# A change to a kernel

A Trainium2 kernel in Tile for eight cores. Each change is traced through the code before it is run; then its result is given, and at the end why.

## The inputs

From the reference program:

~~~python
D_MODEL = 1024
BATCH = 1
SEQ = 1024
DEPTH = 1
CHUNK = 64
EPS = 1e-6
D_MIX = D_MODEL
CONV_K = 4
SSD_HEADS = 8
SSD_HEAD_DIM = 64
SSD_DIM = SSD_HEADS * SSD_HEAD_DIM
SSD_GROUPS = 2
SSD_STATE = 128
SSD_CONV_DIM = SSD_DIM + 2 * SSD_GROUPS * SSD_STATE
ATT_HEADS = 4
ATT_KV_HEADS = 2
ATT_HEAD_DIM = 64
ATT_DIM = ATT_HEADS * ATT_HEAD_DIM
ATT_KV_DIM = ATT_KV_HEADS * ATT_HEAD_DIM
WINDOW = 128
WIN_CHUNKS = WINDOW // CHUNK
GDN_HEADS = 4
GDN_HEAD_K = 64
GDN_HEAD_V = 64
GDN_KDIM = GDN_HEADS * GDN_HEAD_K
GDN_DIM = GDN_HEADS * GDN_HEAD_V
GDN_CONV_DIM = 2 * GDN_KDIM + GDN_DIM
FF = ((8 * D_MODEL // 3 + 255) // 256) * 256
IN_SIZES = (ATT_DIM, ATT_KV_DIM, ATT_KV_DIM,
            SSD_DIM, SSD_CONV_DIM, SSD_HEADS,
            GDN_CONV_DIM, GDN_DIM, GDN_HEADS, GDN_HEADS)
IN_COLS = sum(IN_SIZES)
kernel_name = "hybrid_ssd_swa_gdn_sandwich_block"
_drawn_inputs = setup_float32
def setup_float32(seed: int = 0) -> dict:
    key = jax.random.key(0)
    ks = jax.random.split(key, 24)
    L = DEPTH
    def nrm(k, shape, scale):
        return jax.random.normal(k, shape, jnp.float32) * scale
    def gain(k, shape):
        return 1.0 + 0.05 * jax.random.normal(k, shape, jnp.float32)
    def dt_bias_init(k, shape):
        u = jax.random.uniform(k, shape, jnp.float32, math.log(1e-3), math.log(1e-1))
        dtv = jnp.exp(u)
        return dtv + jnp.log(-jnp.expm1(-dtv))
    def a_log_init(k, shape):
        return jnp.log(jax.random.uniform(k, shape, jnp.float32, 1.0, 16.0))
    return {
        "x": nrm(ks[0], (BATCH, SEQ, D_MODEL), 1.0),
        "pre_mix_norm": gain(ks[1], (L, D_MODEL)),
        "post_mix_norm": gain(ks[2], (L, D_MODEL)),
        "pre_ffn_norm": gain(ks[3], (L, D_MODEL)),
        "post_ffn_norm": gain(ks[4], (L, D_MODEL)),
        "w_in": nrm(ks[5], (L, D_MODEL, IN_COLS), D_MODEL ** -0.5),
        "w_out": nrm(ks[6], (L, D_MIX, D_MODEL), D_MIX ** -0.5),
        "attn_sinks": nrm(ks[7], (L, ATT_HEADS), 0.5),
        "ssd_conv_w": nrm(ks[8], (L, CONV_K, SSD_CONV_DIM), CONV_K ** -0.5),
        "ssd_conv_b": nrm(ks[9], (L, SSD_CONV_DIM), 0.01),
        "ssd_dt_bias": dt_bias_init(ks[10], (L, SSD_HEADS)),
        "ssd_A_log": a_log_init(ks[11], (L, SSD_HEADS)),
        "ssd_D": 1.0 + 0.1 * jax.random.normal(ks[12], (L, SSD_HEADS), jnp.float32),
        "ssd_norm_w": gain(ks[13], (L, SSD_DIM)),
        "gdn_conv_w": nrm(ks[14], (L, CONV_K, GDN_CONV_DIM), CONV_K ** -0.5),
        "gdn_dt_bias": dt_bias_init(ks[15], (L, GDN_HEADS)),
        "gdn_A_log": a_log_init(ks[16], (L, GDN_HEADS)),
        "gdn_norm_w": gain(ks[17], (L, GDN_HEAD_V)),
        "ffn_w_gate": nrm(ks[18], (L, D_MODEL, FF), D_MODEL ** -0.5),
        "ffn_w_up": nrm(ks[19], (L, D_MODEL, FF), D_MODEL ** -0.5),
        "ffn_w_down": nrm(ks[20], (L, FF, D_MODEL), FF ** -0.5),
    }
def setup_float32(seed=0):
    import zlib
    import numpy as np
    out = dict(_drawn_inputs(seed))
    spreads = {}
    factors = {'attn_sinks': 64.0,
     'ssd_conv_b': 5.464,
     'gdn_dt_bias': 34.68,
     'gdn_norm_w': 3.663,
     'gdn_A_log': 8.0}
    for name, (base, spread) in spreads.items():
        noise = np.random.default_rng([zlib.crc32(name.encode()), seed]).standard_normal(out[name].shape)
        drawn = base * np.exp(spread * noise) if base else spread * noise
        out[name] = __import__('jax').numpy.asarray(drawn.astype(out[name].dtype))
    for name, factor in factors.items():
        out[name] = (out[name] * factor).astype(out[name].dtype)
    return out
def setup_inputs():
    return {k: jnp.asarray(v).astype(jnp.bfloat16) for k, v in setup_float32(0).items()}
~~~

## The kernel

This version passes the check below. Parts that the changes do not touch are left out, as marked.

~~~python
import numpy as np
import ml_dtypes
import concourse.bass as bass
import concourse.tile as tile
from concourse import mybir
BF = mybir.dt.bfloat16
F32 = mybir.dt.float32
ACT = mybir.ActivationFunctionType
ALU = mybir.AluOpType
AX = mybir.AxisListType
EPS = 1e-6
NEG = -30000.0
GROUPS = [list(range(8))]
NK = 8
# ... lines 15 to 18 left out
def _tables():
# ... lines 20 to 43 left out
    pct = np.zeros((8, 128, 80), np.float32)
# ... lines 45 to 51 left out
def kernel(tc: tile.TileContext, ins: dict, outs: list) -> None:
# ... lines 53 to 58 left out
    pct_d = nc.inline_tensor(pct_np, name="pct")
    V, S, G, PE = nc.vector, nc.scalar, nc.gpsimd, nc.tensor
    from contextlib import ExitStack
    with ExitStack() as es:
# ... lines 63 to 65 left out
        PSB = {"ps": 4, "gz": 4}
        def ps(shape, dt=F32, tag="ps"):
            cnt[0] += 1
            return PSP.tile(shape, dt, tag=tag, name=f"ps{cnt[0]}", bufs=PSB[tag])
        def T(shape, dt=BF, name=None, tag=None, bufs=1):
            cnt[0] += 1
            return P.tile(shape, dt, name=f"{name or 't'}_{cnt[0]}", tag=tag or name or f"t{cnt[0]}", bufs=bufs)
# ... lines 73 to 75 left out
        win = ins["w_in"][0].rearrange("(k p) c -> p k c", p=128)
        wg1 = slot("wg1")
        g1 = wg1[:, 0:6144].rearrange("p (k c) -> p k c", k=8)
        g1z = wg1[:, 6144:8192].rearrange("p (k c) -> p k c", k=8)
        xo = T([128, 1024], name="xo")
        xp = T([128, 1024], name="xp")
        wba = T([128, NK, 16], name="wba")
        scl = T([128, 36], name="scl")
# ... lines 84 to 89 stand in the diff
        wz = T([128, 512], name="th", bufs=3)
        sp_pid = nc.sync.partition_id()
        nc.sync.dma_start(out=xo[:], in_=x[0, bass.ds(sp_pid * 128, 128), :])
        nc.sync.dma_start(out=xp[:], in_=x[0, bass.ds(((sp_pid + 7) % 8) * 128, 128), :])
# ... lines 94 to 99 stand in the diff
        S.preload_act_table_set("natural_log_exp_and_others")
        nc.sync.dma_start(out=pct[:], in_=pct_d[bass.ds(sp_pid, 1), :, :].rearrange("a p f -> (a p) f"))
        nc.sync.dma_start(out=wba[:, :, 0:8], in_=win[:, :, 3080:3088])
        nc.sync.dma_start(out=wba[:, :, 8:16], in_=win[:, :, 2048:2056])
# ... lines 104 to 110 stand in the diff
        ws1 = slot("ws1")
        s1 = ws1[:, 0:8192].rearrange("p (k c) -> p k c", k=8)
        nc.sync.dma_start(out=s1[:, :, 512:768], in_=win[:, :, 1536:1792])
        nc.sync.dma_start(out=cbr[0:1, :], in_=ins["ssd_conv_b"][:, :])
        nc.sync.dma_start(out=g1[:, :, 0:256], in_=win[:, :, 2056:2312])
        nc.sync.dma_start(out=s1[:, :, 0:512], in_=win[:, :, 1024:1536])
        nc.sync.dma_start(out=s1[:, :, 768:1024], in_=win[:, :, 1792:2048])
        nc.sync.dma_start(out=g1z, in_=win[:, :, 2824:3080])
        V.memset(prb[:], 0.0)
        nc.sync.dma_start(out=scl[:, 28:36], in_=ins["ssd_D"][0, :].partition_broadcast(128))
# ... lines 121 to 128 stand in the diff
        nc.sync.dma_start(out=prb[40:44, :], in_=ins["ssd_norm_w"][0, :].rearrange("(a b) -> a b", b=128))
        nc.sync.dma_start(out=prb[44:45, 0:64], in_=ins["gdn_norm_w"][:, :])
        nc.sync.dma_start(out=prb[44:45, 64:128], in_=ins["gdn_norm_w"][:, :])
        pmb = T([128, 1024], name="pmb")
        nc.sync.dma_start(out=pmb[:], in_=ins["post_mix_norm"][0, :].partition_broadcast(128))
        wo_ = slot("wout")
        wout = wo_[:, 0:8192].rearrange("p (k c) -> p k c", k=8)
        wod = ins["w_out"][0].rearrange("(k p) c -> p k c", p=128)
        for k in range(0, 8, 4):
            nc.sync.dma_start(out=wout[:, k:k + 4, :], in_=wod[:, k:k + 4, :])
        wgd = ins["ffn_w_gate"][0].rearrange("(k p) c -> p k c", p=128)
        wud = ins["ffn_w_up"][0].rearrange("(k p) c -> p k c", p=128)
        wdd = ins["ffn_w_down"][0].rearrange("(k p) c -> p k c", p=128)
# ... lines 142 to 158 left out
        ident = cst[:, 0:128]
# ... lines 160 to 167 left out
        V.memset(hsel[:], 0.0)
        V.memset(hsel[0:64, 0:1], 1.0)
        V.memset(hsel[64:128, 1:2], 1.0)
# ... lines 171 to 177 stand in the diff
            return S.activation(dst, tmp, ACT.Exp, scale=-0.5)
        def warm(pw, n):
            for _ in range(n):
                PE.matmul(pw[:], lhsT=wz[:, 0:128], rhs=wz[:], start=True, stop=True)
        ssq = T([128, 2], F32, name="ssq")
        rst = T([128, 2], F32, name="rst")
        lnv = T([128, 2], F32, name="lnv")
        hTo = T([128, NK, 256], name="hTo")
        dgb = T([128, 7168], name="dg")
        dg = dgb[:].rearrange("p (t c) -> p t c", c=128)
        dgg = dgb[:, 0:3072].rearrange("p (i b c) -> p i b c", i=4, c=128)
        dgs = dgb[:, 3072:7168].rearrange("p (i b c) -> p i b c", i=4, c=128)
        prmT = T([128, 64], F32, name="prmT")
        pw = ps([128, 512], tag="gz")
# ... lines 192 to 198 stand in the diff
        def diag_v(n):
            for _ in range(n):
                i, b = kd.pop(0)
                V.tensor_scalar(dgg[:, i, b, :], identh, pwg[:, i, b:b + 1], None, op0=ALU.mult)
        def diag_p(d, w_, b):
            G.tensor_tensor(d[:, :, b, :], idb, w_[:, :, b:b + 1].to_broadcast([128, 4, 128]), op=ALU.mult)
        kd = [(i, b) for b in (2, 3) for i in range(4)]
# ... lines 206 to 221 stand in the diff
            for k in range(4):
                kk = hf * 4 + k
                PE.matmul(pt[:, k, :], lhsT=xx[:, kk * 128:(kk + 1) * 128], rhs=dr[i][:], start=True, stop=True)
# ... lines 225 to 252 stand in the diff
        neg = T([128, 12], F32, name="neg")
# ... lines 254 to 276 stand in the diff
        da = T([128, 12], F32, name="da")
        V.scalar_tensor_tensor(da[:], sp[:], -1.0, an[:], op0=ALU.mult, op1=ALU.mult)
# ... lines 279 to 282 left out
        def decay_rr(lo):
            r2 = T([128, 2, 4, 128], name="rr", bufs=2)
            for z, eng in ((1, G), (0, V)):
                eng.tensor_tensor(r2[:, z], mle.unsqueeze(1).to_broadcast([128, 4, 128]),
                                  dah[:, z, lo:lo + 4].unsqueeze(2).to_broadcast([128, 4, 128]), op=ALU.mult)
            rrt[lo] = r2
        def decay_pe(lo):
            pe = ps([128, 4, 128])
            PE.matmul(pe[:], lhsT=ident, rhs=negm.unsqueeze(1).to_broadcast([128, 4, 128]), start=True, stop=False)
            for z in range(2):
# ... lines 293 to 299 stand in the diff
        def gconv_e(lo):
            S.copy(gT[:, lo:lo + 2, :], pg[lo][:])
        def gconv_a(lo):
            pc[lo] = ps([128, 2, 128])
            for t in (lo, lo + 1):
                blk = gcol[t] // 128
                for i in range(4):
                    PE.matmul(pc[lo][:, t - lo, :], lhsT=dgg[:, i, blk, :], rhs=gT[:, t, i:i + 128], start=(i == 0), stop=(i == 3))
        def gconv_t(lo):
            th[lo] = T([128, 2, 128], F32, name="th", bufs=3)
            S.activation(th[lo][:], pc[lo][:], ACT.Tanh)
        def gconv_m(lo, dst):
            V.scalar_tensor_tensor(dst, th[lo][:], 1.0, pc[lo][:], op0=ALU.add, op1=ALU.mult)
# ... lines 313 to 332 stand in the diff
        gconv_m(0, gq[:, 0:2, :])
        sq = T([128, 4, 128], name="sq")
        V.tensor_tensor(sq[:, 0:2], gq[:, 0:2], gq[:, 0:2], op=ALU.mult)
        pkk = [ps([128, 2, 128]) for _ in range(2)]
        for hh in range(4):
            o_, t = (hh % 2) * 64, hh // 2
            PE.matmul(pkk[hh % 2][:, t, :], lhsT=gq[o_:o_ + 64, t, :], rhs=gq[o_:o_ + 64, t, :], start=True, stop=True)
        pn = ps([128, 4], tag="gz")
# ... lines 341 to 343 left out
        AN = T([128, 4, 128], name="AN")
        ANr = T([128, 4, 128], F32, name="f2k", bufs=3)
# ... lines 346 to 353 stand in the diff
        V.reciprocal(r2k[:], ns[:, 0:4])
        dneg = T([128, 4], F32, name="dneg")
        V.scalar_tensor_tensor(dneg[:], r2k[:], -1.0, beta[:], op0=ALU.mult, op1=ALU.mult)
        for hh in (0, 2):
            V.tensor_scalar(AN[:, hh, :], ANr[:, hh, :], dneg[:, hh:hh + 1], None, op0=ALU.mult)
        for hh in (1, 3):
            S.activation(AN[:, hh, :], ANr[:, hh, :], ACT.Copy, scale=dneg[:, hh:hh + 1])
        rn = T([128, 8], F32, name="rn")
        mhalf = T([128, 4], F32, name="mhalf")
# ... lines 363 to 369 stand in the diff
        for t_ in TP:
            V.tensor_copy(t_[:, 0:512].rearrange("p (h c) -> p h c", h=4), ident.unsqueeze(1).to_broadcast([128, 4, 128]))
        def bc4(a):
            return a.unsqueeze(2).to_broadcast([128, 4, 64])
        def bc8(a):
            return a.unsqueeze(2).to_broadcast([128, 8, 64])
        sT = T([128, 8, 131], name="sT")
        sxb = T([128, 8, 128], name="sxb")
        sx, sB, sC = sxb[:, 0:4], sxb[:, 4:6], sxb[:, 6:8]
        Es = T([128, 8, 128], name="Es")
# ... lines 380 to 392 left out
        def ps_a(lo, j):
            if j == 0:
                pp[lo] = ps([128, 2, 131])
            t = lo + j
            for k in range(NK):
                PE.matmul(pp[lo][:, j, :], lhsT=s1[:, k, t * 128:t * 128 + 128], rhs=hTo[:, k, 125:256], start=(k == 0), stop=(k == NK - 1))
        def ps_e(lo, eng):
            (S.copy if eng is S else V.tensor_copy)(sT[:, lo:lo + 2, :], pp[lo][:])
        def ps_c(lo):
            sc[lo] = ps([128, 2, 128])
            for j in range(2):
                t = lo + j
                PE.matmul(sc[lo][:, j, :], lhsT=cbr[0:1, t * 128:t * 128 + 128], rhs=hrow[0:1, :], start=True, stop=False)
                for i in range(4):
                    PE.matmul(sc[lo][:, j, :], lhsT=dgs[:, i, t, :], rhs=sT[:, t, i:i + 128], start=False, stop=(i == 3))
        def ps_t(lo):
            th[lo] = T([128, 2, 128], F32, name="th", bufs=3)
            S.activation(th[lo][:], sc[lo][:], ACT.Tanh)
        def ps_m(lo):
            V.scalar_tensor_tensor(sxb[:, lo:lo + 2, :], th[lo][:], 1.0, sc[lo][:], op0=ALU.add, op1=ALU.mult)
        hold = {}
        def st_kv_T():
# ... lines 415 to 418 left out
        def st_kv_e():
            S.copy(kqv[:, 0:8], hold["pkq"][:].rearrange("p t (h d) -> p (t h) d", h=2))
        def st_kv_s():
# ... lines 422 to 425 left out
        def st_kv_g():
# ... lines 427 to 434 left out
            hold["pq"] = ps([128, 2, 128], BF)
# ... lines 436 to 439 left out
        def st_E(lo):
            pE[lo] = decay_pe(lo)
        def st_Ee(lo):
            S.activation(Es[:, lo:lo + 4, :], pE[lo][:], ACT.Exp)
        def st_T(lo):
            if lo == 4:
                hold["ptb"] = ps([128, 2, 128], BF)
                for t in range(2):
                    PE.transpose(hold["ptb"][:, t, :], sB[:, t, :], ident)
            else:
                hold[lo] = ps([128, 2, 128], BF)
                for t in range(2):
                    PE.transpose(hold[lo][:, t, :], sx[:, lo + t, :], ident)
        def st_Te(lo):
            if lo == 4:
                S.copy(Bt[:], hold["ptb"][:])
            else:
                S.copy(xt_[:, lo * 2:lo * 2 + 4, :], hold[lo][:].rearrange("p t (h d) -> p (t h) d", h=2))
        def st_x(lo):
            h = slice(lo * 2, lo * 2 + 4)
            V.tensor_tensor(xdt[:, h, :], xt_[:, h, :], bc4(sp[:, h]), op=ALU.mult)
            V.tensor_tensor(xdec[:, h, :], xdt[:, h, :], bc4(ex[:, 1, h]), op=ALU.mult)
        def st_state():
# ... lines 463 to 465 left out
        def st_state_e():
# ... lines 467 to 469 left out
        def st_ssend():
# ... lines 471 to 474 left out
        szs = T([128, 512], name="szs")
        szg = T([128, 256], name="szg")
        mix = T([128, 1024], name="mix")
        mixT = T([128, NK, 128], name="mixT")
        def z_p(nm, w_, lo, n, ks):
            if ks[0] == 0:
                hold[nm] = ps([128, 512])
            for k in ks:
                PE.matmul(hold[nm][:, 0:n], lhsT=hTo[:, k, 128:256], rhs=w_[:, k, lo:lo + n], start=(k == 0), stop=(k == NK - 1))
        def z_t(nm, n):
            hold[nm + "t"] = T([128, 512], F32, name="f2k", bufs=3)
            S.activation(hold[nm + "t"][:, 0:n], hold[nm][:, 0:n], ACT.Tanh, scale=0.5)
        def z_m(nm, dst, n):
# ... lines 488 to 509 stand in the diff
                if stages:
                    for f in stages.pop(0):
                        f()
# ... lines 513 to 516 left out
        for k in range(7):
            b = 1 << k
            bank = []
            for hf in range(2):
                pz = ps([128, 3, 128], tag="gz")
# ... lines 522 to 554 left out
            fill()
        WU = T([128, 2, 4, 64], name="WU")
        gsend32 = T([128, 192], F32, name="gsend")
        gsend = gsend32[:].bitcast(BF)
        gsM = gsend[:, 0:128].rearrange("p (t d) -> p t d", t=2)
        gsN = gsend32[:, 64:192].rearrange("p (t d) -> p t d", t=2)
        pmn = ps([128, 2, 2, 64], tag="gz")
        for t in range(2):
            pwu = ps([128, 2, 128], tag="gz")
            for c in range(2):
# ... lines 565 to 571 stand in the diff
                PE.matmul(pmn[o_:o_ + 64, t, 0, :], lhsT=WU[:, 0, hh, :], rhs=kdt[:, hh, :], start=True, stop=True)
# ... lines 573 to 579 stand in the diff
            (recv,) = cc.sems
            inc = cc.remote_dma_broadcast_einops(grecv32[:], gsend32[:], remote_sem=recv, repeat="R p f -> S p R f")
            cc.wait_inc(recv, inc, acquire=[grecv32[:]])
# ... lines 583 to 635 stand in the diff
            for k in range(NK):
                PE.matmul(pv[:, t, :], lhsT=hTo[:, k, t * 128:(t + 1) * 128], rhs=a1[:, k, 384:512], start=(k == 0), stop=(k == NK - 1))
# ... lines 638 to 640 left out
        for g in range(2):
            p_ = ps([128, 2, 256])
            PE.matmul(p_[:].rearrange("p j k -> p (j k)"), lhsT=ident, rhs=attb[:, g * 512:g * 512 + 512], start=True, stop=False)
            for j in range(2):
                PE.matmul(p_[:, j, :], lhsT=qsb[g * 64:g * 64 + 64, j, :], rhs=ksb[g * 64:g * 64 + 64, :], start=False, stop=(j == 1))
# ... lines 646 to 648 left out
        es_ = T([128, 4], F32, name="es_")
        den = T([128, 4], F32, name="den")
        psb = T([128, 4, 256], name="xp")
        def at_mx(g):
            V.tensor_reduce(mx[:, 2 * g:2 * g + 2], pss[g][:], axis=AX.X, op=ALU.max)
        def at_nm():
            V.tensor_tensor(mx[:], mx[:], scl[:, 24:28], op=ALU.max)
            V.tensor_scalar(nmx[:], mx[:], -1.0, None, op0=ALU.mult)
            V.tensor_tensor(es_[:], scl[:, 24:28], mx[:], op=ALU.subtract)
        def at_exp(h):
            S.activation(psb[:, h, :], pss[h // 2][:, h % 2, :], ACT.Exp, bias=nmx[:, h:h + 1], accum_out=den[:, h:h + 1])
        pTT = T([128, 8, 128], name="junk")
        def at_T():
            hold["ptp"] = ps([128, 8, 128], BF)
            for h in range(4):
                for t in range(2):
                    PE.transpose(hold["ptp"][:, h * 2 + t, :], psb[:, h, t * 128:(t + 1) * 128], ident)
        def at_Te(e, sl):
            (S.copy if e is S else V.tensor_copy)(pTT[:, sl], hold["ptp"][:, sl])
# ... lines 668 to 673 left out
        def at_m():
            V.tensor_tensor(den[:], den[:], es_[:], op=ALU.add)
            V.reciprocal(den[:], den[:])
            V.tensor_tensor(mix[:, 0:256].rearrange("p (h d) -> p h d", h=4), hold["po"][:],
                            den[:].unsqueeze(2).to_broadcast([128, 4, 64]), op=ALU.mult)
        def at_mT():
            hold["pmt0"] = ps([128, 2, 128], BF)
            for k in range(2):
# ... lines 682 to 688 stand in the diff
        Wc = T([128, 8, 8], F32, name="Wc")
        tm = T([128, 8, 8], F32, name="tm")
        Rs = T([128, 8, 8], F32, name="Rs")
        G.memset(Rs[:, 7, :], 0.0)
        G.tensor_tensor(tm[:], tot, pct[:, 56:64].unsqueeze(2).to_broadcast([128, 8, 8]), op=ALU.mult)
        for c in range(6, -1, -1):
            G.tensor_tensor(Rs[:, c, :], Rs[:, c + 1, :], tm[:, c + 1, :], op=ALU.add)
        G.tensor_tensor(Rs[:], Rs[:], pct[:, 64:72].unsqueeze(2).to_broadcast([128, 8, 8]), op=ALU.add)
        def ss_w():
            S.activation(Wc[:], Rs[:], ACT.Exp)
        scs = {}
        def ss_s(c, eng):
            scs[c] = T([128, 512], name="scs", bufs=3)
            eng.tensor_tensor(scs[c][:].rearrange("p (h d) -> p h d", h=8), srecv[:, c, 0:512].rearrange("p (h d) -> p h d", h=8),
                              Wc[:, c, :].unsqueeze(2).to_broadcast([128, 8, 64]), op=ALU.mult)
        def ss_p(cs):
            if cs[0] == 0:
                hold["ppv"] = ps([128, 512], tag="gz")
            for c in cs:
                PE.matmul(hold["ppv"][:], lhsT=ident, rhs=scs[c][:], start=(c == 0), stop=(c == 6))
# ... lines 709 to 711 left out
        def ss_yd():
            hold["pyd"] = ps([128, 8, 64])
# ... lines 714 to 721 stand in the diff
            G.tensor_tensor(eas.rearrange("p (h d) -> p h d", h=8), szs[:].rearrange("p (h d) -> p h d", h=8), bc8(ex[:, 0, 0:8]), op=ALU.mult)
        def ss_gy():
            G.tensor_tensor(ysz, ysum[:], szs[:], op=ALU.mult)
        def ss_yo():
            hold["pyo"] = ps([128, 2, 256])
            for g in range(2):
                PE.matmul(hold["pyo"][:, g, :], lhsT=sC[:, g, :], rhs=Pv[:, g * 256:g * 256 + 256], start=True, stop=True)
        yo = T([128, 512], F32, name="f2k", bufs=3)
# ... lines 730 to 736 stand in the diff
            sl = slice(g * 256, g * 256 + 256)
            V.tensor_tensor(yo[:, sl], hold["pyo"][:, g, :], eas[:, sl], op=ALU.mult)
            V.tensor_tensor(g_[:, sl], yo[:, sl], ysz[:, sl], op=ALU.add)
        def ss_q(g):
            sl = slice(g * 256, g * 256 + 256)
            S.activation(jk[:, sl], g_[:, sl], ACT.Square, accum_out=gssS[:, g:g + 1])
# ... lines 743 to 747 left out
        def ss_mT():
            hold["pmt1"] = ps([128, 4, 128])
            for k in range(4):
                PE.matmul(hold["pmt1"][:, k, :], lhsT=g_[:, k * 128:k * 128 + 128], rhs=drs[k // 2][:], start=True, stop=True)
        def ss_mTe():
            V.tensor_tensor(mixT[:, 2:4, :], hold["pmt1"][:, 0:2, :], prbT[:, 40:42].unsqueeze(2).to_broadcast([128, 2, 128]), op=ALU.mult)
            for k in (2, 3):
# ... lines 755 to 774 stand in the diff
            for hh in range(4):
# ... lines 776 to 830 stand in the diff
        for par in range(2):
            o_ = par * 64
            for t in range(2):
# ... lines 834 to 856 stand in the diff
        pa = [ps([128, 512], tag="gz") for _ in range(2)]
        def oproj(ns_, ks, last=False):
            for n in ns_:
                for k in ks:
                    PE.matmul(pa[n][:], lhsT=mixT[:, k, :], rhs=wout[:, k, n * 512:n * 512 + 512], start=(k == 0), stop=(last and k == ks[-1]))
        oproj([0, 1], [0, 1])
        pmt2 = ps([128, 2, 128], BF)
# ... lines 864 to 872 stand in the diff
        load_gu(4)
        def norm_residual(pa, wb, resid, dst, nm):
            s2 = T([128, 3], F32, name=f"s2{nm}")
            j2 = T([128, 1024], BF, name="junk")
            t2 = T([128, 1024], F32, name="f4k")
            for n in range(2):
                sl = slice(n * 512, n * 512 + 512)
                S.activation(j2[:, sl], pa[n][:], ACT.Square, accum_out=s2[:, n:n + 1])
# ... lines 881 to 884 left out
            for n in range(2):
                sl = slice(n * 512, n * 512 + 512)
# ... lines 887 to 930 left out
        pf = [ps([128, 512], tag="gz") for _ in range(2)]
# ... lines 932 to 943 left out
~~~

## The check

Each version is built for the chip and then run in the instruction-level simulator with its race detector on. The run must end, and the outputs must be finite and agree with the reference within bounds. A version can fail by a data race, a semaphore race, a deadlock, NaN or inf, wrong values, a read of memory that it has not written, or a refusal by the build. The simulator fills memory that was never written with NaN and refuses most reads of bytes that still belong to an earlier tile. Tile gives a tile its slot at its first write; tiles of one tag take their slots in the order in which the code first writes them, while other ready work may be reordered; a deadlock over slots is found when the kernel is built.

## Change 1, to the kernel above

~~~diff
--- before.py
+++ after.py
@@ -84,6 +84,7 @@
         pct = T([128, 80], F32, name="pct")
         cst = T([128, NCST], name="cst")
         prm = T([128, 128], name="prm")
+        prs = T([128, 128], name="prs")
         prb = T([128, 128], name="prb")
         cbr = T([128, 1024], name="junk")
         epsb = T([128, 1], F32, name="epsb")
@@ -94,6 +95,7 @@
         nc.scalar.dma_start(out=cst[:, 0:256], in_=const_d[:, 0:256])
         V.memset(wz[:], 0.0)
         V.memset(prm[:], 0.0)
+        V.memset(prs[:], 0.0)
         V.memset(epsb[:], EPS)
         nc.scalar.dma_start(out=prm[0:24, :], in_=ins["gdn_conv_w"][0].rearrange("a (b c) -> (a b) c", c=128))
         nc.scalar.dma_start(out=prm[24:32, :], in_=ins["pre_mix_norm"][0, :].rearrange("(a b) -> a b", b=128))
@@ -104,7 +106,7 @@
         for (o, nm, n) in ((8, "gdn_dt_bias", 4), (20, "gdn_A_log", 4), (0, "ssd_dt_bias", 8), (12, "ssd_A_log", 8)):
             nc.gpsimd.dma_start(out=scl[:, o:o + n], in_=ins[nm][0, :].partition_broadcast(128))
         nc.sync.dma_start(out=g1[:, :, 256:512], in_=win[:, :, 2312:2568])
-        nc.sync.dma_start(out=prm[32:64, :], in_=ins["ssd_conv_w"][0].rearrange("a (b c) -> (a b) c", c=128))
+        nc.sync.dma_start(out=prs[0:32, :], in_=ins["ssd_conv_w"][0].rearrange("a (b c) -> (a b) c", c=128))
         nc.sync.dma_start(out=cst[:, 256:768], in_=const_d[:, 256:768])
         nc.sync.dma_start(out=g1[:, :, 512:768], in_=win[:, :, 2568:2824])
         nc.sync.dma_start(out=cst[:, 768:NCST], in_=const_d[:, 768:NCST])
@@ -121,8 +123,11 @@
         nc.sync.dma_start(out=scl[:, 24:28], in_=ins["attn_sinks"][0, :].partition_broadcast(128))
         wa1 = slot("wa1")
         a1 = wa1[:, 0:8192].rearrange("p (k c) -> p k c", k=8)
-        for c0 in (0, 512):
-            nc.sync.dma_start(out=a1[:, :, c0:c0 + 512], in_=win[:, :, c0:c0 + 512])
+        for j in range(2):
+            for g in range(2):
+                nc.sync.dma_start(out=a1[:, :, j * 128 + g * 64:j * 128 + g * 64 + 64], in_=win[:, :, (2 * g + j) * 64:(2 * g + j) * 64 + 64])
+        nc.sync.dma_start(out=a1[:, :, 256:512], in_=win[:, :, 256:512])
+        nc.sync.dma_start(out=a1[:, :, 512:1024], in_=win[:, :, 512:1024])
         attb = T([128, 1024], name="attb")
         nc.sync.dma_start(out=attb[:], in_=bias_d[bass.ds(sp_pid, 1), :, :].rearrange("a p f -> (a p) f"))
         nc.sync.dma_start(out=prb[32:40, :], in_=ins["pre_ffn_norm"][0, :].rearrange("(a b) -> a b", b=128))
@@ -171,7 +176,7 @@
         hrow = T([1, 128], name="hrow")
         V.memset(hrow[:], 0.5)
         Zall = T([128, 3584], name="Zall")[:].rearrange("p (k c) -> p k c", k=7)
-        G.memset(Zall, 0.0)
+        V.memset(Zall, 0.0)
         v_pid = nc.vector.partition_id()
         def rsqrt(dst, src, scale, tmp):
             S.activation(tmp, src, ACT.Ln, scale=scale, bias=epsb[:, 0:1])
@@ -192,7 +197,7 @@
         warm(pw, 4)
         pst0 = ps([128, 128], BF, tag="gz")
         PE.transpose(pst0[:], prm[:], ident)
-        V.tensor_copy(prmT[:], pst0[:, 0:64])
+        V.tensor_copy(prmT[:, 0:32], pst0[:, 0:32])
         pwg = prmT[:, 0:24].rearrange("p (i b) -> p i b", i=4)
         pws = prmT[:, 32:64].rearrange("p (i b) -> p i b", i=4)
         idb = identh.unsqueeze(1).to_broadcast([128, 4, 128])
@@ -206,16 +211,14 @@
         junk1 = T([128, 1024], name="x1")
         junk2 = T([128, 1024], name="mix")
         S.activation(junk1[:], xo[:], ACT.Square, accum_out=ssq[:, 1:2])
+        V.scalar_tensor_tensor(junk2[:], xp[:], 1.0, xp[:], op0=ALU.mult, op1=ALU.mult, accum_out=ssq[:, 0:1])
         rsqrt(rst[:, 1:2], ssq[:, 1:2], 1.0 / 1024, lnv[:, 1:2])
-        S.activation(junk2[:], xp[:], ACT.Square, accum_out=ssq[:, 0:1])
         rsqrt(rst[:, 0:1], ssq[:, 0:1], 1.0 / 1024, lnv[:, 0:1])
         dr = {1: T([128, 128], name="dr1"), 0: T([128, 128], name="dr0")}
         V.tensor_scalar(dr[1][:], ident, rst[:, 1:2], None, op0=ALU.mult)
-        diag_v(3)
+        V.tensor_scalar(dr[0][:], ident, rst[:, 0:1], pct[:, 72:73], op0=ALU.mult, op1=ALU.mult)
         for b in (4, 5, 0, 1):
             diag_p(dgg, pwg, b)
-        for b in (4, 5, 0, 1, 2, 3, 6, 7):
-            diag_p(dgs, pws, b)
         def xT(i, hf):
             pt = ps([128, 4, 128])
             xx = (xp, xo)[i]
@@ -225,28 +228,18 @@
             return pt
         def pmw(hf, n):
             return prmT[:, 24 + hf * 4:28 + hf * 4].unsqueeze(2).to_broadcast([128, 4, n])
-        warm(pw, 3)
+        warm(pw, 5)
         pth = [xT(1, 0), xT(1, 1)]
+        ptp_ = [xT(0, 0), xT(0, 1)]
         V.tensor_tensor(hTo[:, 0:4, 128:256], pth[0][:], pmw(0, 128), op=ALU.mult)
-        V.tensor_scalar(dr[0][:], ident, rst[:, 0:1], pct[:, 72:73], op0=ALU.mult, op1=ALU.mult)
         for k in range(4):
             S.activation(hTo[:, 4 + k, 128:256], pth[1][:, k, :], ACT.Copy, scale=prmT[:, 28 + k:29 + k])
-        warm(pw, 1)
-        ptp_ = [xT(0, 0), xT(0, 1)]
+        an = T([128, 12], F32, name="an")
+        S.activation(an[:], scl[:, 12:24], ACT.Exp)
         V.tensor_tensor(hTo[:, 0:4, 0:128], ptp_[0][:], pmw(0, 128), op=ALU.mult)
         pba = ps([128, 16])
         for k in range(NK):
             PE.matmul(pba[:], lhsT=hTo[:, k, 128:256], rhs=wba[:, k, :], start=(k == 0), stop=(k == NK - 1))
-        V.tensor_tensor(hTo[:, 4:8, 0:128], ptp_[1][:], pmw(1, 128), op=ALU.mult)
-        gcol = [256, 384, 0, 128, 512, 640]
-        pg = {}
-        def gproj(lo):
-            pg[lo] = ps([128, 2, 131], tag="gz")
-            for j in range(2):
-                c = gcol[lo + j]
-                for k in range(NK):
-                    PE.matmul(pg[lo][:, j, :], lhsT=g1[:, k, c:c + 128], rhs=hTo[:, k, 125:256], start=(k == 0), stop=(k == NK - 1))
-        gproj(0)
         pre = T([128, 12], F32, name="pre")
         V.tensor_tensor(pre[:, 0:8], pba[:, 8:16], scl[:, 0:8], op=ALU.add)
         V.tensor_tensor(pre[:, 8:12], pba[:, 4:8], scl[:, 8:12], op=ALU.add)
@@ -254,23 +247,35 @@
         V.scalar_tensor_tensor(neg[:], pre[:], -1.0, pre[:], op0=ALU.mult, op1=ALU.min)
         nb = T([128, 4], F32, name="nb")
         V.tensor_scalar(nb[:], pba[:, 0:4], -1.0, 80.0, op0=ALU.mult, op1=ALU.min)
+        V.tensor_tensor(hTo[:, 4:8, 0:128], ptp_[1][:], pmw(1, 128), op=ALU.mult)
+        diag_v(8)
+        gcol = [256, 384, 0, 128, 512, 640]
+        pg = {}
+        def gproj(lo, js=(0, 1), tag="gz"):
+            if 0 in js:
+                pg[lo] = ps([128, 2, 131], tag=tag)
+            for j in js:
+                c = gcol[lo + j]
+                for k in range(NK):
+                    PE.matmul(pg[lo][:, j, :], lhsT=g1[:, k, c:c + 128], rhs=hTo[:, k, 125:256], start=(k == 0), stop=(k == NK - 1))
+        gproj(0)
         u = T([128, 12], F32, name="u")
-        an = T([128, 12], F32, name="an")
-        S.activation(an[:], scl[:, 12:24], ACT.Exp)
+        eb = T([128, 4], F32, name="eb")
         S.activation(u[:], neg[:], ACT.Exp)
-        eb = T([128, 4], F32, name="eb")
+        S.activation(eb[:], nb[:], ACT.Exp)
+        S.preload_act_table_set("natural_log")
         w1 = T([128, 12], F32, name="w1")
         V.tensor_scalar(w1[:], u[:], 1.0, None, op0=ALU.add)
         ln = T([128, 12], F32, name="ln")
-        S.preload_act_table_set("natural_log")
         S.activation(ln[:], w1[:], ACT.Ln)
-        S.activation(eb[:], nb[:], ACT.Exp)
         S.preload_act_table_set("exp_and_others")
         cor = T([128, 12], F32, name="cor")
         V.scalar_tensor_tensor(cor[:], w1[:], -1.0, u[:], op0=ALU.add, op1=ALU.subtract)
         rw1 = T([128, 12], F32, name="rw1")
         V.reciprocal(rw1[:], w1[:])
         V.tensor_tensor(cor[:], cor[:], rw1[:], op=ALU.mult)
+        gT = T([128, 6, 131], name="gT")
+        V.tensor_copy(gT[:, 0:2, :], pg[0][:])
         V.tensor_tensor(ln[:], ln[:], cor[:], op=ALU.subtract)
         sp = T([128, 12], F32, name="sp")
         V.scalar_tensor_tensor(sp[:], pre[:], 0.0, ln[:], op0=ALU.max, op1=ALU.add)
@@ -293,7 +298,6 @@
                 PE.matmul(pe[:], lhsT=mgt, rhs=rrt[lo][:, z], start=False, stop=(z == 1))
             return pe
         decay_rr(8)
-        gT = T([128, 6, 131], name="gT")
         gq = T([128, 4, 128], name="gq")
         gv = T([128, 2, 128], name="gv")
         pc, th = {}, {}
@@ -313,20 +317,20 @@
         beta = T([128, 4], F32, name="beta")
         V.tensor_scalar(beta[:], eb[:], 1.0, None, op0=ALU.add)
         V.reciprocal(beta[:], beta[:])
-        diag_v(5)
+        gconv_a(0)
+        gconv_t(0)
         gproj(4)
-        gconv_e(0)
         Eg = T([128, 4, 128], name="Eg")
         ex = T([128, 3, 12], F32, name="ex")
         pcs = ps([128, 3, 12])
         for r, m_ in enumerate((mle, mgt, ones)):
             for z in range(2):
                 PE.matmul(pcs[:, r, :], lhsT=m_, rhs=dah[:, z], start=(z == 0), stop=(z == 1))
-        gconv_a(0)
-        gconv_t(0)
         pE8 = decay_pe(8)
         S.activation(Eg[:], pE8[:], ACT.Exp)
         S.activation(ex[:], pcs[:], ACT.Exp)
+        pst1 = ps([128, 128], BF, tag="gz")
+        PE.transpose(pst1[:], prs[:], ident)
         ssend32 = T([128, 264], F32, name="ssend")
         ssend = ssend32[:].bitcast(BF)
         ngeg = T([128, 4], F32, name="ngeg")
@@ -346,8 +350,8 @@
         for par in range(2):
             V.tensor_tensor(ANr[:, par::2, :], pkk[par][:], Eg[:, par::2, :], op=ALU.mult)
         gconv_e(4)
-        gproj(2)
         gconv_a(4)
+        V.tensor_copy(prmT[:, 32:64], pst1[:, 0:32])
         ns = T([128, 8], F32, name="ns")
         V.tensor_scalar(ns[:, 0:4], pn[:], EPS, None, op0=ALU.add)
         r2k = T([128, 4], F32, name="r2k")
@@ -363,7 +367,8 @@
         G.memset(mhalf[:], -0.5)
         pow0 = G.tensor_tensor(rn[:, 0:4], ns[:, 0:4], mhalf[:], op=ALU.pow)
         gconv_t(4)
-        decay_rr(0)
+        for b in (4, 5, 0, 1, 2, 3, 6, 7):
+            diag_p(dgs, pws, b)
         TP = [T([128, 640], name=f"TP{hf}") for hf in range(2)]
         Tm = [t_[:, 0:256] for t_ in TP]
         Pm = [t_[:, 256:512] for t_ in TP]
@@ -488,22 +493,22 @@
             V.scalar_tensor_tensor(dst[:], hold[nm + "t"][:, 0:n], 1.0, hold[nm][:, 0:n], op0=ALU.add, op1=ALU.mult)
         stages = [
             [lambda: gconv_m(4, gv[:]), lambda: ps_a(4, 0)],
-            [lambda: ps_a(4, 1), lambda: gconv_e(2), lambda: ps_e(4, V)],
-            [st_kv_T, st_kv_s, lambda: gconv_a(2), lambda: st_E(0)],
-            [st_kv_e, lambda: gconv_t(2), lambda: ps_c(4), lambda: decay_rr(4)],
-            [st_kv_g, lambda: ps_t(4), lambda: st_Ee(0), lambda: ps_a(0, 0), lambda: gconv_m(2, gq[:, 2:4, :])],
+            [lambda: ps_a(4, 1)],
+            [st_kv_T, st_kv_s, lambda: ps_e(4, V)],
+            [st_kv_e, lambda: ps_c(4)],
+            [st_kv_g, lambda: ps_t(4), lambda: ps_a(0, 0)],
             [lambda: ps_m(4), lambda: ps_a(0, 1)],
-            [lambda: ps_e(0, V), lambda: ps_a(2, 0), lambda: st_T(4)],
-            [lambda: ps_c(0), lambda: ps_a(2, 1), lambda: st_Te(4)],
-            [lambda: ps_t(0), lambda: ps_e(2, V), lambda: st_E(4)],
-            [lambda: ps_m(0), lambda: ps_c(2), lambda: st_Ee(4)],
-            [lambda: ps_t(2), lambda: st_T(0), lambda: ps_a(6, 0)],
-            [lambda: ps_m(2), lambda: st_Te(0), lambda: ps_a(6, 1)],
-            [lambda: st_x(0), lambda: st_T(2), lambda: ps_e(6, V)],
-            [lambda: st_Te(2), lambda: ps_c(6)],
-            [lambda: st_x(2), lambda: ps_t(6)],
-            [st_state],
-            [st_state_e, st_ssend, lambda: ps_m(6)],
+            [lambda: ps_e(0, V), lambda: st_T(4), lambda: ps_a(2, 0)],
+            [lambda: st_Te(4), lambda: ps_c(0), lambda: decay_rr(0)],
+            [lambda: ps_t(0), lambda: ps_a(2, 1)],
+            [lambda: ps_m(0), lambda: ps_e(2, V), lambda: gproj(2, (0,), "ps")],
+            [lambda: ps_c(2), lambda: st_T(0)],
+            [lambda: ps_t(2), lambda: st_Te(0), lambda: gproj(2, (1,))],
+            [lambda: ps_m(2), lambda: st_x(0), lambda: gconv_e(2)],
+            [lambda: st_T(2), lambda: st_Te(2), lambda: gconv_a(2)],
+            [lambda: gconv_t(2), lambda: gconv_m(2, gq[:, 2:4, :])],
+            [lambda: st_x(2), st_state, st_state_e],
+            [st_ssend],
         ]
         def fill(n=1):
             for _ in range(n):
@@ -565,7 +570,7 @@
                 PE.matmul(pwu[:, c, :], lhsT=Pm[t][:, c * 128:c * 128 + 128], rhs=rwv[:, 2 * t + c, :], start=True, stop=True)
             V.tensor_tensor(WU[:, :, 2 * t:2 * t + 2, :], pwu[:].rearrange("p c (a d) -> p a c d", a=2),
                             br[:, 2 * t:2 * t + 2].unsqueeze(1).unsqueeze(3).to_broadcast([128, 2, 2, 64]), op=ALU.mult)
-        fill(2)
+        fill(1)
         for t in range(2):
             for par in range(2):
                 hh, o_ = 2 * t + par, par * 64
@@ -573,7 +578,6 @@
                 PE.matmul(pmn[o_:o_ + 64, t, 1, :], lhsT=kdt[:, hh, :], rhs=WU[:, 1, hh, :], start=True, stop=True)
         V.tensor_tensor(gsM, pmn[:, :, 0, :], gI[:], op=ALU.add)
         S.copy(gsN, pmn[:, :, 1, :])
-        fill(99)
         grecv32 = T([128, 8, 192], F32, name="grecv")
         grecv = grecv32[:].rearrange("p c f -> p (c f)").bitcast(BF).rearrange("p (c f) -> p c f", c=8)
         with tc.collective(replica_groups=GROUPS, shared_outs=[grecv32[:]], sems=1, stream="g") as cc:
@@ -583,53 +587,44 @@
         gate = T([1, 8], F32, name="gate")
         nc.sync.dma_start(out=gate[:], in_=gsend32[0:1, 184:192])
         load_gu(0)
-        scr = T([128, 7168], name="dg")
-        def sb(lo, n, dt=BF):
-            a = scr[:, lo:lo + n]
+        fill(99)
+        scz = T([128, 3584], name="Zall")
+        def sz(lo, n, dt=BF):
+            a = scz[:, lo:lo + n]
             return a.bitcast(F32) if dt == F32 else a
-        z_p("zg", g1z, 0, 256, range(0, 8))
         V.tensor_tensor(sq[:, 2:4], gq[:, 2:4], gq[:, 2:4], op=ALU.mult)
+        pq = ps([128, 2, 128])
+        for j in range(2):
+            for k in range(NK):
+                PE.matmul(pq[:, j, :], lhsT=a1[:, k, j * 128:j * 128 + 128], rhs=hTo[:, k, 128:256], start=(k == 0), stop=(k == NK - 1))
+        qsb = T([128, 2, 128], name="qsb")
+        S.mul(qsb[:], pq[:], 0.125)
         st_q_T()
         st_q_e()
         G.tensor_tensor(qet[:], kqv[:, 8:12, :], bc4(ex[:, 0, 8:12]), op=ALU.mult)
-        pqk = [ps([128, 2, 128]) for _ in range(2)]
+        pqk = [ps([128, 2, 128], tag="gz") for _ in range(2)]
         for hh in range(4):
             o_, t = (hh % 2) * 64, hh // 2
             PE.matmul(pqk[hh % 2][:, t, :], lhsT=gq[o_:o_ + 64, t, :], rhs=gq[o_:o_ + 64, 2 + t, :], start=True, stop=True)
-        z_t("zg", 256)
         pn2 = ps([128, 4], tag="gz")
         for t in range(2):
             PE.matmul(pn2[:, t * 2:t * 2 + 2], lhsT=sq[:, 2 + t, :], rhs=hsel[:], start=True, stop=True)
-        pbc = ps([128, 2, 128], tag="gz")
-        for g in range(2):
-            PE.matmul(pbc[:, g, :], lhsT=sB[:, g, :], rhs=sC[:, g, :], start=True, stop=True)
-        pqw = ps([128, 4, 128], BF, tag="gz")
-        for t in range(2):
-            PE.transpose(pqw[:, 2 + t, :], WU[:, 0, 2 * t:2 * t + 2, :].rearrange("p h d -> p (h d)"), ident)
         V.tensor_scalar(ns[:, 4:8], pn2[:], EPS, None, op0=ALU.add)
         G.tensor_tensor(rn[:, 4:8], ns[:, 4:8], mhalf[:], op=ALU.pow)
-        QK = sb(6656, 512).rearrange("p (h c) -> p h c", h=4)
+        QK = sz(0, 512).rearrange("p (h c) -> p h c", h=4)
         for hh in range(4):
             V.scalar_tensor_tensor(QK[:, hh, :], pqk[hh % 2][:, hh // 2, :], rn[:, hh:hh + 1], Eg[:, hh, :], op0=ALU.mult, op1=ALU.mult)
-        z_m("zg", szg, 256)
-        pq = ps([128, 2, 128])
-        for hh in range(4):
-            j, g = hh % 2, hh // 2
-            for k in range(NK):
-                PE.matmul(pq[g * 64:g * 64 + 64, j, :], lhsT=a1[:, k, hh * 64:hh * 64 + 64], rhs=hTo[:, k, 128:256], start=(k == 0), stop=(k == NK - 1))
-        qsb = T([128, 2, 128], name="qsb")
-        S.mul(qsb[:], pq[:], 0.125)
         pk = ps([128, 256])
         for k in range(NK):
             PE.matmul(pk[:], lhsT=a1[:, k, 256:384], rhs=hTo[:, k, :], start=(k == 0), stop=(k == NK - 1))
         ksb = T([128, 256], name="ksb")
         S.copy(ksb[:], pk[:])
+        pqw = ps([128, 4, 128], BF, tag="gz")
+        for t in range(2):
+            PE.transpose(pqw[:, 2 + t, :], WU[:, 0, 2 * t:2 * t + 2, :].rearrange("p h d -> p (h d)"), ident)
         for t in range(2):
             PE.transpose(pqw[:, t, :], qet[:, 2 * t:2 * t + 2, :].rearrange("p h d -> p (h d)"), ident)
-        MT = sb(0, 1024).rearrange("p (h c) -> p h c", h=8)
-        for g in range(2):
-            V.tensor_tensor(MT[:, g * 4:g * 4 + 4, :], pbc[:, g, :].unsqueeze(1).to_broadcast([128, 4, 128]), Es[:, g * 4:g * 4 + 4, :], op=ALU.mult)
-        qw = sb(4096, 512).rearrange("p (h c) -> p h c", h=4)
+        qw = sz(512, 512).rearrange("p (h c) -> p h c", h=4)
         V.tensor_copy(qw, pqw[:])
         pv = ps([128, 2, 128])
         for t in range(2):
@@ -682,7 +677,7 @@
                 PE.transpose(hold["pmt0"][:, k, :], mix[:, k * 128:(k + 1) * 128], ident)
         def at_mTe():
             S.copy(mixT[:, 0:2, :], hold["pmt0"][:])
-        xD = sb(4608, 512).rearrange("p (h d) -> p h d", h=8)
+        xD = sz(1024, 512).rearrange("p (h d) -> p h d", h=8)
         G.tensor_tensor(xD, xt_[:], bc8(scl[:, 28:36]), op=ALU.mult)
         prbT = T([128, 48], F32, name="prbT")
         tot = srecv32[:, :, 256:264]
@@ -714,8 +709,6 @@
             for hh in range(8):
                 PE.matmul(hold["pyd"][:, hh, :], lhsT=MT[:, hh, :], rhs=xdt[:, hh, :], start=True, stop=True)
         ysum = T([128, 512], F32, name="f2k", bufs=3)
-        ysz = sb(1024, 1024, F32)
-        eas = sb(2048, 1024, F32)
         def ss_ys():
             V.tensor_tensor(ysum[:], hold["pyd"][:].rearrange("p a b -> p (a b)"), xD.rearrange("p a b -> p (a b)"), op=ALU.add)
         def ss_ga():
@@ -730,7 +723,6 @@
         gssS = T([128, 2], F32, name="gssS")
         grsS = T([128, 2], F32, name="grsS")
         lnS = T([128, 2], F32, name="lnS")
-        g_ = sb(6144, 512)
         jk = T([128, 512], name="rwv")
         drs = [T([128, 128], name=f"drs{g}") for g in range(2)]
         def ss_g(g):
@@ -755,20 +747,12 @@
                 S.activation(mixT[:, 2 + k, :], hold["pmt1"][:, k, :], ACT.Copy, scale=prbT[:, 40 + k:41 + k])
         RM = grecv[:, :, 0:128].rearrange("p c (t d) -> p c t d", t=2)
         RN = grecv32[:, :, 64:192].rearrange("p c (t d) -> p c t d", t=2)
-        Sall = sb(3072, 1024).rearrange("p (c d) -> p c d", c=8)
+        Sall = sz(1536, 1024).rearrange("p (c d) -> p c d", c=8)
         V.memset(Sall[:, 0, :], 0.0)
         rq8 = T([128, 4], F32, name="rq8")
         rq64 = T([128, 4], F32, name="rq64")
         V.tensor_scalar(rq8[:], rn[:, 4:8], 0.0625, None, op0=ALU.mult)
         V.scalar_tensor_tensor(rq64[:], rq8[:], 4.0 / 64, rq8[:], op0=ALU.mult, op1=ALU.mult)
-        ss_w()
-        at_mx(0)
-        at_mx(1)
-        at_nm()
-        for h in range(4):
-            at_exp(h)
-        S.activation(es_[:], es_[:], ACT.Exp)
-        ss_yd()
         V.tensor_copy(Sall[:, 1, :].rearrange("p (t d) -> p t d", t=2), RN[:, 0])
         def scan(c):
             pS = ps([128, 2, 64], tag="gz")
@@ -776,55 +760,85 @@
                 o_, t = (hh % 2) * 64, hh // 2
                 PE.matmul(pS[o_:o_ + 64, t, :], lhsT=RM[o_:o_ + 64, c, t, :], rhs=Sall[o_:o_ + 64, c, t * 64:t * 64 + 64], start=True, stop=True)
             V.tensor_tensor(Sall[:, c + 1, :].rearrange("p (t d) -> p t d", t=2), pS[:], RN[:, c], op=ALU.add)
+        ss_w()
         scan(1)
-        z_p("zs", a1, 512, 512, range(0, 2))
+        at_mx(0)
+        ps_a(6, 0)
+        scan(2)
+        at_mx(1)
+        at_nm()
+        ps_a(6, 1)
+        st_E(0)
+        st_Ee(0)
+        ps_e(6, S)
+        at_exp(0)
+        at_exp(1)
+        decay_rr(4)
+        scan(3)
         ss_s(0, V)
         ss_s(1, G)
-        scan(2)
-        z_p("zs", a1, 512, 512, range(2, 4))
+        z_p("zs", a1, 512, 512, range(0, 3))
+        at_exp(2)
+        at_exp(3)
+        S.activation(es_[:], es_[:], ACT.Exp)
+        scan(4)
         ss_s(2, V)
-        scan(3)
-        z_p("zs", a1, 512, 512, range(4, 6))
-        ss_ys()
-        ss_p([0])
-        scan(4)
-        z_p("zs", a1, 512, 512, range(6, 8))
+        ss_p([0, 1])
+        ps_c(6)
+        ps_t(6)
+        st_E(4)
+        scan(5)
+        ps_m(6)
+        ss_s(3, G)
+        z_p("zs", a1, 512, 512, range(3, 8))
+        st_Ee(4)
         z_t("zs", 512)
-        ss_p([1])
-        ss_s(3, G)
-        ss_s(4, V)
-        scan(5)
+        scan(6)
+        Sb = T([128, 2, 64], name="Sb")
+        V.tensor_copy(Sb[:], Sall[:, bass.ds(v_pid, 1), :].rearrange("p a (t d) -> p (a t) d", t=2))
+        scr = T([128, 7168], name="dg")
+        def sb(lo, n, dt=BF):
+            a = scr[:, lo:lo + n]
+            return a.bitcast(F32) if dt == F32 else a
+        MT = sb(0, 1024).rearrange("p (h c) -> p h c", h=8)
+        ysz = sb(1024, 1024, F32)
+        eas = sb(2048, 1024, F32)
+        g_ = sb(6144, 512)
         at_T()
         at_Te(S, slice(0, 4))
-        ss_p([2])
+        pbc = ps([128, 2, 128], tag="gz")
+        for g in range(2):
+            PE.matmul(pbc[:, g, :], lhsT=sB[:, g, :], rhs=sC[:, g, :], start=True, stop=True)
+        z_m("zs", szs, 512)
+        ss_ga()
+        at_Te(V, slice(4, 8))
+        ss_s(4, V)
         ss_s(5, G)
-        z_m("zs", szs, 512)
-        scan(6)
-        ss_gy()
-        ss_ga()
-        ss_p([3, 4])
-        Sb = T([128, 2, 64], name="Sb")
-        V.tensor_copy(Sb[:], Sall[:, bass.ds(v_pid, 1), :].rearrange("p a (t d) -> p (a t) d", t=2))
+        for g in range(2):
+            V.tensor_tensor(MT[:, g * 4:g * 4 + 4, :], pbc[:, g, :].unsqueeze(1).to_broadcast([128, 4, 128]), Es[:, g * 4:g * 4 + 4, :], op=ALU.mult)
         ss_s(6, V)
+        ss_p([2, 3, 4])
+        z_p("zg", g1z, 0, 256, range(0, 8))
+        z_t("zg", 256)
         S.preload_act_table_set("natural_log_exp_and_others")
-        at_Te(S, slice(4, 8))
         for i in range(1, 4):
             load_gu(i)
         vn = T([128, 4, 64], name="vn")
         gss = T([128, 4], F32, name="gss")
         grs = T([128, 4], F32, name="grs")
         lng = T([128, 4], F32, name="lng")
-        o2 = sb(5120, 512, F32).rearrange("p (t a e) -> p t a e", t=2, a=2)
-        og = sb(5632, 512, F32).rearrange("p (t a e) -> p t a e", t=2, a=2)
+        o2 = sz(2560, 512, F32).rearrange("p (t a e) -> p t a e", t=2, a=2)
+        og = sz(3072, 512, F32).rearrange("p (t a e) -> p t a e", t=2, a=2)
         pvn = [ps([128, 2, 64]) for _ in range(2)]
         for t in range(2):
             for par in range(2):
                 o_ = par * 64
                 PE.matmul(pvn[par][:, t, :], lhsT=qw[o_:o_ + 64, 2 + t, :], rhs=Sb[o_:o_ + 64, t, :], start=True, stop=True)
-        ss_p([5, 6])
+        z_m("zg", szg, 256)
         for par in range(2):
             V.tensor_tensor(vn[:].rearrange("p (t a) d -> p t a d", a=2)[:, :, par, :], pvn[par][:],
                             WU[:, 1].rearrange("p (t a) d -> p t a d", a=2)[:, :, par, :], op=ALU.add)
+        ss_p([5, 6])
         ss_pe()
         at_o()
         pog = [ps([128, 2, 64]) for _ in range(2)]
@@ -834,23 +848,26 @@
                 PE.matmul(pog[par][:, t, :], lhsT=qw[o_:o_ + 64, t, :], rhs=Sb[o_:o_ + 64, t, :], start=True, stop=False)
                 PE.matmul(pog[par][:, t, :], lhsT=QK[:, 2 * t + par, :], rhs=vn[:, 2 * t + par, :], start=False, stop=True)
         at_m()
-        pstb = ps([128, 128], BF, tag="gz")
-        PE.transpose(pstb[:], prb[:], ident)
-        at_mT()
         szg4 = szg[:].rearrange("p (t a e) -> p t a e", t=2, a=2)
         for par in range(2):
             S.activation(o2[:, :, par, :], pog[par][:], ACT.Square)
             V.tensor_tensor(og[:, :, par, :], pog[par][:], szg4[:, :, par, :], op=ALU.mult)
+        ss_yd()
+        pstb = ps([128, 128], BF, tag="gz")
+        PE.transpose(pstb[:], prb[:], ident)
+        at_mT()
         V.tensor_reduce(gss[:], o2.rearrange("p t a e -> p (t a) e"), axis=AX.X, op=ALU.add)
         V.tensor_tensor(gss[:], gss[:], rq64[:], op=ALU.mult)
         rsqrt(grs[:], gss[:], 1.0, lng[:])
         at_mTe()
+        ss_ys()
+        V.tensor_tensor(ysz, ysum[:], szs[:], op=ALU.mult)
         ss_yo()
+        V.tensor_tensor(grs[:], grs[:], rq8[:], op=ALU.mult)
+        V.tensor_tensor(mix[:, 768:1024].rearrange("p (h e) -> p h e", h=4), og.rearrange("p t a e -> p (t a) e"), bc4(grs[:]), op=ALU.mult)
         V.tensor_copy(prbT[:], pstb[:, 0:48])
         ss_g(0)
         ss_q(0)
-        V.tensor_tensor(grs[:], grs[:], rq8[:], op=ALU.mult)
-        V.tensor_tensor(mix[:, 768:1024].rearrange("p (h e) -> p h e", h=4), og.rearrange("p t a e -> p (t a) e"), bc4(grs[:]), op=ALU.mult)
         ss_g(1)
         ss_q(1)
         ss_r()
@@ -864,9 +881,9 @@
         for k in range(2):
             PE.transpose(pmt2[:, k, :], mix[:, (6 + k) * 128:(7 + k) * 128], ident)
         S.activation(mixT[:, 6:8, :], pmt2[:], ACT.Copy, scale=prbT[:, 44:45])
+        oproj([0, 1], [6, 7])
         ss_d()
         ss_mT()
-        oproj([0, 1], [6, 7])
         ss_mTe()
         oproj([0], [2, 3, 4, 5], True)
         oproj([1], [2, 3, 4, 5], True)
~~~

### Trace

1. Hunks in order.
- `prs` [128,128] bf16 (256 B a partition) is added and zeroed on V. `ssd_conv_w` goes to `prs[0:32]`.
- `a1` is loaded with its query columns permuted. The `Zall` memset moves from G to V.
- `prmT` is filled in two parts, from `pst0` and `pst1` (both tag "gz").
- The xp square moves to V with `accum_out`. dr[0], the diagonals, `an`, `eb` and gproj are reordered.
- `gproj` gains `js` and `tag`. The stage list is rewritten: ps_a(6)..ps_m(6), st_E and st_Ee leave it.
- `fill(2)` becomes `fill(1)`, and `fill(99)` moves behind the g collective and `load_gu(0)`.
- `scz` takes tag "Zall" and `scr` (tag "dg") moves late. QK, qw, xD, Sall, o2 and og move to `scz`.
- Query projection uses 128-wide weights. The scan, z, ss and at calls are interleaved anew, as is the tail.

2. `prs`: the source is 4 x 1024 seen as 32 rows of 128, matching `prs[0:32, :]`. The memset covers the other rows, so the transpose has no unwritten input. `prmT[:, 0:32]` holds 24 gdn rows and 8 norm rows. `prmT[:, 32:64]` comes from `pst1[:, 0:32]`, which equals the old rows 32..63. `pws` is only a view; its first readers, the `diag_p(dgs, pws, b)` calls, stand after `V.tensor_copy(prmT[:, 32:64], pst1[:, 0:32])`. Right.

3. `a1`: j=0,g=0 puts head 0 at 0:64; j=0,g=1 head 2 at 64:128; j=1,g=0 head 1 at 128:192; j=1,g=1 head 3 at 192:256. The old code put head hh at partitions (hh//2)*64 of plane hh%2. The new `lhsT=a1[:, k, j * 128:j * 128 + 128]` gives heads 0 and 2 in plane 0, and 1 and 3 in plane 1: the same. Columns 256:512 and 512:1024 are loaded, so all 1024 are written. In `pq`, plane 1's start clears bank bits after plane 0's sum is complete; only bits are cleared, as the Trainium skill's PSUM page states.

4. Is the V square legal? Both SBUF inputs are the same tile, so the quadrants agree; `ssq[:, 0:1]` is F32. (x*1)*x summed gives the old value if the accumulator adds; the Trainium skill does not say which reduction this form uses. Nothing printed contradicts a sum, and some risk stays.

5. Front part. Tag "ps" holds pth x2 and ptp_ x2, four slots; `pba` is fifth and takes pth[0]'s after the V multiply, which does not depend on `pba`. `hTo[:, 4:8, 0:128]` is written before `gproj(0)` reads 125:256. `diag_v(8)` empties the eight entries of `kd` (blocks 2, 3) before `gconv_a(0)`, whose blocks are 2 and 3. G writes 4, 5, 0, 1 for the later ones. `eb` uses Exp before the natural_log preload, then Ln, then exp_and_others for Tanh. Consistent.

6. Stages. `th[4]`: gconv_t(4), gconv_m(4) in stage 0, ps_t(4) in stage 4, ps_m(4) in stage 5. `th[2]`: ps_t(2), ps_m(2), then gconv_t(2), gconv_m(2). No key is overwritten before its read. `gproj(2, (0,), "ps")` makes pg[2], and `gproj(2, (1,))` fills its second half before `gconv_e(2)`. Live "ps" tiles around stages 9 to 11 are pg2, sc2 and hold[0], with sc0 and pp2 already read: at most four. `st_state` needs Bt and xdec: st_Te(4), st_x(0), st_x(2) precede it. sC is not in the state.

7. `fill(1)`: fourteen loop fills plus one run fifteen stages; `kdt` comes from st_kv_g, whose body is left out, in stage 4. `sq[:, 2:4]` reads `gq[:, 2:4]` after `fill(99)`, so gconv_m(2) has been issued.

8. Could `load_gu(0)` hang now that ps_a(6) still reads s1 and z_p still reads g1z and a1? The slot lines are left out. ps_a(6), z_p and st_ssend read nothing that load_gu writes; a delayed weight load holds no producer of its own release in the printed code.

9. `scz`: QK 0:512, qw 512:1024, xD 1024:1536, Sall 1536:2560, o2 2560:3072, og 3072:3584. They are disjoint and end at 3584. Zall's printed uses precede it. `scr`: MT 0:1024, ysz 1024:2048, eas 2048:3072, g_ 6144:6656. The last dgs reader is `ps_c(6)`, before the first scr writer `ss_ga()`. Closures over MT, eas and g_ are first called after the assignments.

10. cbr shares "junk" with pTT; ps_c(6) reads cbr before `at_Te` first writes pTT. "rr" has two slots: rr(8), rr(0), then rr(4) takes rr(8)'s, read long before by decay_pe(8). Es halves are written by st_Ee(0) and st_Ee(4) before MT reads them; sC is written by ps_m(6) before `pbc`.

11. "scs" has three slots. Writes 0, 1, 2, then `ss_p([0, 1])`, then 3 and 4 in the slots of 0 and 1. Then `ss_s(5, G)` wants slot 2 and `ss_s(6, V)` wants slot 3's, while `ss_p([2, 3, 4])` stands after both in the code. Is this a cycle? ss_p(2) needs only scs[2] and the ppv sum; ss_p(3) needs ss_s(3, G), issued before ss_s(5). PE work ahead (at_T, pbc) needs at_exp, sB and sC. None waits on ss_s(5) or ss_s(6). So PE can run ss_p(2) and (3) while G and V wait. No cycle follows.

12. Late "ps": pss0, pss1, pp6, pE0 make four; zs takes pE0's slot after st_Ee(0), sc6 takes pp6's after ps_e(6, S), and pE4 takes a pss slot after at_exp. Then ptp, zg, pvn x2, po, pog x2, pyd, pmt0 and pyo each follow a printed evacuation that does not need them. `z_m("zg")` comes after the pvn matmuls but needs only zg. "gz": ppv stays to ss_pe; scans, pbc and pstb need one each, pa two.

13. "f2k" order: ANr, zs, zg, ysum, yo; ysum takes ANr's slot and yo that of zs, both read. `ysz` is computed after ss_ys and szs. oproj starts at k=0, adds 6, 7 after mixT[6:8] is written, and stops on 2..5.

14. No certain fault is found. The riskiest new access is scs[5] and scs[6] written ahead of ss_p in code order, closed by `ss_p([2, 3, 4])` depending only on earlier tiles. Next are the V accumulator form and the unseen slot lines. The forecast is a pass, with a slot deadlock as the main alternative.

Verdict before the run: it passes the check (chance of passing: 72 in 100).

### Result

The version passed the check.

## Why change 1 passed

A near version read memory that it had not written, or went out of bounds:

~~~text
concourse.bass_interp.WorkerFailure: Worker process crashed during simulation: 1 (exit code 1), 2 (exit code 1), 3 (exit code 1), 4 (exit code 1), 5 (exit code 1), 6 (exit code 1), 7 (exit code 1), 8 (exit code 1)
Worker 1 raised RuntimeError: Attempt to read data for sbuf tensor Es_85_420 (id: 73) accessed memory that's uninitialized
(The other workers' errors are in this exception's `raised`, and on stderr.)
~~~

From that version to this one:

~~~diff
--- before.py
+++ after.py
@@ -769,4 +769,6 @@
         at_nm()
         ps_a(6, 1)
+        st_E(0)
+        st_Ee(0)
         ps_e(6, S)
         at_exp(0)
~~~

The place where the near version broke is `Es`. The change drops `st_E(0)`, `st_Ee(0)`, `st_E(4)` and `st_Ee(4)` from `stages`, while the `MT` multiply still reads `Es[:, g * 4:g * 4 + 4, :]` for g = 0 and 1, so all 8 planes. The only printed writes are `S.activation(Es[:, lo:lo + 4, :], pE[lo][:], ACT.Exp)`, four planes per call. Here `st_Ee(0)` after `ps_a(6, 1)` fills planes 0 to 3 and `st_Ee(4)` after `z_p` fills planes 4 to 7. Both stand before the `MT` loop, and Tile makes the reader wait for writes already traced.

The inputs are there too: `decay_rr(0)` is in a stage that has been issued by the end of `fill(99)`, and `decay_rr(4)` precedes `st_E(4)`.

The near version lacks exactly `st_E(0)` and `st_Ee(0)`. Planes 0 to 3 then have no printed writer, and its run stopped with `Es_85_420` "accessed memory that's uninitialized". The message names the tensor but no instruction; the reader is likely the g = 0 `MT` multiply. In the kernel before the change the stage entries wrote both halves. The deciding rule, that for most reads each byte needs a write before its first read, comes from the check and the message.

The trace in hindsight. Step 10 decided it: "Es halves are written by st_Ee(0) and st_Ee(4) before MT reads them". It closes the very risk that the near version shows, though the last step ranked the `scs` slots as riskier. The recounts hold: fourteen loop fills plus one reach fifteen stages, `kd` has eight entries, and `scz` ends at 3584. Step 8 on `load_gu` and step 6 on `st_state` rest on left-out bodies. The pass settles for this check the doubts over the slot deadlock at `scs` and over V's `accum_out` being a sum; it shows nothing about the chip.

To carry over. When calls that fill a tile in parts are taken out of a stage list and placed again by hand, check that every part still has its writing call before the first read of the whole tile.
